# Transformer block: attention, recurrent and pooling mixers, gated feed-forward, final norm

A Trainium2 kernel in Tile, and a series of changes to it. Each change is traced through the code, then its result is given.

The kernel runs 256 tokens through a normalised input projection, eight attention heads, a gated linear recurrence, a windowed pooling branch, a gated merge, a gated feed-forward and a final norm. Weights arrive by DMA in staging tiles; the scalar and vector engines split each into a high and a low F32R part, and TensorE sums the products of the parts in PSUM. The feed-forward first builds a list `line` of `Piece` objects; `run` then traces them in order, splitting up to `LOOK` pieces ahead and calling each piece's `post` functions after its matmuls. Each feed-forward group multiplies seven prepared forms in `hs` with four weight tiles and collects the sums in `bank` tiles. Tile's dependency tracking on tiles and slots orders the engines; no semaphore is written by hand.

## The inputs

The reference program's inputs, by name, type and shape:

~~~text
x: float32 [1, 256, 2048]
g_mix: float32 [1, 2048]
w_in: float32 [1, 2048, 12296]
b_forget: float32 [1, 8]
conv_w: float32 [1, 4, 1024]
conv_b: float32 [1, 1024]
w_rg: float32 [1, 8, 128, 128]
b_rg: float32 [1, 1024]
w_ig: float32 [1, 8, 128, 128]
b_ig: float32 [1, 1024]
lru_lambda: float32 [1, 1024]
w_pool: float32 [1, 4, 256, 256]
pool_scale: float32 [1, 1024]
w_branch_rnn: float32 [1, 1024, 2048]
w_branch_attn: float32 [1, 1024, 2048]
w_branch_pool: float32 [1, 1024, 2048]
w_out: float32 [1, 2048, 2048]
g_ffn: float32 [1, 2048]
w_ffn_in: float32 [1, 2048, 11264]
w_ffn_out: float32 [1, 5632, 2048]
g_final: float32 [2048]
~~~

## The kernel

This version passes the check below.

~~~python
from contextlib import ExitStack
import concourse.bass as bass
import concourse.tile as tile
from concourse import mybir
from concourse._compat import with_exitstack
F32 = mybir.dt.float32
F32R = mybir.dt.float32r
AF = mybir.ActivationFunctionType
ALU = mybir.AluOpType
P = 128
T = 256
D = 2048
KD = D // P
DB = 1024
KB = DB // P
H = 8
FF = 5632
NF = FF // P
EPS = 1e-6
WIN = (2, 4, 8, 16)
PADW = 16
VB = 344
RAW = 2 * 3 * VB
MASKED = -1e30
KNORM = 10
GATES = (2, 2, 2, 4)
CHUNKS = (4, 4, 4, 4, 4, 2)
SLOTS = (1, 1, 1, 1, 1, 2)
PLAIN = ()
LOOK = 3
LEAD = 8
RAW2 = 4
WARM = 8
AHEAD = 200
GM, GF, CW, CB, BR, BI, LM, PS, BF, GL = 0, 16, 32, 64, 72, 80, 88, 96, 104, 112
NV = 128
@with_exitstack
def block_kernel(ctx: ExitStack, tc: tile.TileContext, xT, vec,
                 wvf, wqk, wxy, wpi, wgate, wri, wpool, wbr, wout, wffi, wffo, out):
    nc = tc.nc
    V, S, G, PE = nc.vector, nc.scalar, nc.gpsimd, nc.tensor
    const = ctx.enter_context(tc.tile_pool(name="const", bufs=1))
    hl_p = ctx.enter_context(tc.tile_pool(name="hl", bufs=4))
    acc_p = tc.alloc_tile_pool(name="acc", bufs=4, space=bass.MemoryType.PSUM)
    aux_p = tc.alloc_tile_pool(name="aux", bufs=4, space=bass.MemoryType.PSUM)
    sm = ctx.enter_context(tc.tile_pool(name="sm", bufs=2))
    raw_p = tc.alloc_tile_pool(name="raw", bufs=3, side="right")
    def acc():
        return acc_p.tile([P, 512], F32, name="acc")
    def aux(dt=F32):
        return aux_p.tile([P, 512], dt, name="aux")
    def load(src, n):
        r = raw_p.tile([P, RAW], F32, name="raw")
        nc.sync.dma_start(r[:, :n], src)
        return r
    def split(r, a, n):
        hi = hl_p.tile([P, RAW // 2], F32R, name="whi")
        lo = hl_p.tile([P, RAW // 2], F32R, name="wlo")
        with tc.high_priority(offset=AHEAD):
            S.copy(hi[:, :n], r[:, a:a + n])
            V.tensor_sub(lo[:, :n], r[:, a:a + n], hi[:, :n].bitcast(F32))
        return hi, lo
    def pieces(src, n, parts):
        r = load(src, parts * n)
        return [split(r, i * n, n) for i in range(parts)]
    def mm_t(ps, hi, lo, rhs, nk, first, last):
        for k in range(nk):
            w = slice(k * P, (k + 1) * P)
            PE.matmul(ps, lhsT=hi[:, w], rhs=rhs(k), start=first and k == 0, stop=False)
            PE.matmul(ps[:, :T], lhsT=lo[:, w], rhs=rhs(k)[:, :T], start=False,
                      stop=last and k == nk - 1)
    def mm_n(ps, hi, lo, rhs, nk, first, last):
        for k in range(nk):
            w = slice(k * P, (k + 1) * P)
            o = ps[:, :T]
            PE.matmul(o, lhsT=hi[:, w], rhs=rhs(k)[:, :T], start=first and k == 0, stop=False)
            PE.matmul(o, lhsT=hi[:, w], rhs=rhs(k)[:, T:], start=False, stop=False)
            PE.matmul(o, lhsT=lo[:, w], rhs=rhs(k)[:, :T], start=False, stop=last and k == nk - 1)
    def evac_t(ps, dst, scale=1.0):
        tmp = sm.tile([P, T], F32, name="evt")
        with tc.high_priority(offset=AHEAD):
            if scale == 1.0:
                S.copy(tmp, ps[:, T:])
                V.tensor_add(dst, ps[:, :T], tmp)
            else:
                S.activation(tmp, ps[:, T:], AF.Copy, scale=scale)
                V.scalar_tensor_tensor(dst, ps[:, :T], scale, tmp, ALU.mult, ALU.add)
    def proj_t(src, rhs, bank=None):
        ps = acc() if bank is None else bank
        for i, (hi, lo) in enumerate(pieces(src, 1024, 2)):
            mm_t(ps, hi, lo, lambda k, i=i: rhs(i * 8 + k), 8, i == 0, i == 1)
        return ps
    vecs = const.tile([P, NV], F32, name="vecs")
    x_p = ctx.enter_context(tc.tile_pool(name="x", bufs=1))
    xt = x_p.tile([P, KD, T], F32, name="xt")
    hT_p = tc.alloc_tile_pool(name="hT", bufs=1)
    hT = hT_p.tile([P, KD, 2 * T], F32R, name="hT")
    yB_p = tc.alloc_tile_pool(name="yB", bufs=1)
    yB = yB_p.tile([P, KB, 2 * T], F32R, name="yB")
    at_p = tc.alloc_tile_pool(name="attn", bufs=2)
    vhl = at_p.tile([P, 2, 2, DB], F32R, name="vhl", bufs=1)
    st_p = tc.alloc_tile_pool(name="start", bufs=1)
    nc.sync.dma_start(vecs, vec)
    ones = const.tile([P, P], F32, name="ones")
    G.memset(ones, 1.0)
    part = st_p.tile([P, T], F32, name="part")
    warm = aux()
    for _ in range(WARM):
        PE.matmul(warm[:, :P], lhsT=ones, rhs=ones, start=True, stop=True)
    def prepare_x(k):
        g_ = vecs[:, GM + k:GM + k + 1]
        with tc.high_priority(offset=AHEAD):
            S.activation(hT[:, k, :T], xt[:, k, :], AF.Copy, scale=g_)
            V.scalar_tensor_tensor(hT[:, k, T:], xt[:, k, :], g_, hT[:, k, :T].bitcast(F32),
                                   ALU.mult, ALU.subtract)
        sq = part
        if k:
            sq = st_p.tile([P, T], F32, name="sq", bufs=2)
        S.square(sq, xt[:, k, :])
        if k:
            G.tensor_add(part, part, sq)
    def rsqrt_mean(dst, ss, n, pool, nm):
        ms = pool.tile([P, n], F32, name=nm[0])
        rt = pool.tile([P, n], F32, name=nm[1])
        r0 = pool.tile([P, n], F32, name="nr", bufs=1)
        for i, part in enumerate(ss):
            w = n // len(ss)
            V.tensor_scalar(ms[:, i * w:(i + 1) * w], part, 1.0 / D, EPS, ALU.mult, ALU.add)
        S.sqrt(rt, ms)
        V.reciprocal(r0, rt)
        V.tensor_mul(rt, r0, r0)
        V.tensor_mul(rt, rt, ms)
        V.tensor_scalar(rt, rt, -0.5, 1.5, ALU.mult, ALU.add)
        if dst is None:
            return r0, rt
        V.tensor_mul(dst, r0, rt)
    def rhs_h(k):
        return hT[:, k, :]
    def log_sigmoid(dst, z, n, nm):
        ab = const.tile([P, n], F32, name=nm + "ab")
        w = const.tile([P, n], F32, name=nm + "w")
        a = const.tile([P, n], F32, name=nm + "a")
        V.scalar_tensor_tensor(ab, z, -1.0, z, ALU.mult, ALU.max)
        S.activation(ab, ab, AF.Exp, scale=-1.0)
        V.tensor_scalar_add(w, ab, 2.0)
        V.reciprocal(w, w)
        V.tensor_mul(ab, ab, w)
        V.tensor_mul(w, ab, ab)
        V.tensor_scalar_mul(a, w, 1.0 / 17.0)
        for c in (15, 13, 11, 9, 7, 5, 3):
            V.scalar_tensor_tensor(a, a, 1.0 / c, w, ALU.add, ALU.mult)
        V.scalar_tensor_tensor(a, a, 1.0, ab, ALU.add, ALU.mult)
        V.tensor_scalar_min(w, z, 0.0)
        V.scalar_tensor_tensor(dst, a, -2.0, w, ALU.mult, ALU.add)
    ident_f = at_p.tile([P, P], F32, name="ident_f", bufs=1)
    ident = const.tile([P, P], F32R, name="ident")
    G.memset(ident_f, 0.0)
    G.affine_select(out=ident_f, in_=ident_f, compare_op=ALU.not_equal, fill=1.0, base=0,
                    pattern=[[-1, P]], channel_multiplier=1)
    G.tensor_copy(ident, ident_f)
    mask = at_p.tile([P, 3 * P], F32, name="mask", bufs=1)
    G.memset(mask, 0.0)
    for c in (0, 2):
        G.affine_select(out=mask[:, c * P:(c + 1) * P], in_=mask[:, c * P:(c + 1) * P],
                        compare_op=ALU.is_ge, fill=MASKED, base=0, pattern=[[-1, P]],
                        channel_multiplier=1)
    tri = at_p.tile([P, 2, T], F32, name="tri", bufs=1)
    G.memset(tri, 1.0)
    for t in range(2):
        G.affine_select(out=tri[:, t, :], in_=tri[:, t, :], compare_op=ALU.is_ge, fill=0.0,
                        base=-t * P, pattern=[[1, T]], channel_multiplier=-1)
    LF = at_p.tile([P, H, T], F32R, name="LF", bufs=1)
    RF = at_p.tile([P, H, T], F32R, name="RF", bufs=1)
    for o, v, first in ((LF, -1.0, 64), (RF, 1.0, 0)):
        G.memset(o.bitcast(F32), 0.0)
        for base in (-first, -first - 32):
            G.affine_select(out=o, in_=o, compare_op=ALU.not_equal, fill=v, base=base,
                            pattern=[[-1, H], [0, T]], channel_multiplier=1)
    ps = [[(acc if j < 2 else aux)() for _ in range(2)] for j in range(3)]
    rcol = const.tile([P, 2], F32, name="rcol")
    def stats():
        pss = aux()
        PE.matmul(pss[:, :T], lhsT=ones, rhs=part, start=True, stop=True)
        for t in range(2):
            PE.matmul(pss[:, T + t:T + t + 1], lhsT=part[:, t * P:(t + 1) * P], rhs=ones[:, :1],
                      start=True, stop=True)
        Rall = st_p.tile([P, T + 2], F32, name="Rall")
        rsqrt_mean(Rall, [pss[:, :T + 2]], T + 2, st_p, ("r1ms", "r1rt"))
        G.tensor_copy(rcol, Rall[:, T:])
        return Rall[:, :T]
    def normalise(k):
        g_ = vecs[:, GM + k:GM + k + 1]
        xn = st_p.tile([P, T], F32, name="xn", bufs=2)
        G.tensor_mul(xn, xt[:, k, :], Rrow)
        S.activation(hT[:, k, :T], xn, AF.Copy, scale=g_)
        V.scalar_tensor_tensor(hT[:, k, T:], xn, g_, hT[:, k, :T].bitcast(F32), ALU.mult, ALU.subtract)
    W3 = 3 * VB
    loaded = normal = 0
    for k in range(0, KD, 2):
        r = raw_p.tile([P, RAW], F32, name="raw")
        for c in range(2):
            ahead = k + c if k < 2 else min(KD - 1, 2 * k + c)
            new = range(loaded, ahead + 1)
            for kx in new:
                nc.sync.dma_start(xt[:, kx, :], xT[:, kx, :])
            loaded = max(loaded, ahead + 1)
            step = W3 if k + c else VB
            for a in range(c * W3, (c + 1) * W3, step):
                nc.sync.dma_start(r[:, a:a + step], wvf[k // 2, :, a:a + step])
            for kx in new:
                prepare_x(kx)
        if k == KNORM:
            Rrow = stats()
        for c in range(2):
            step = W3 if k + c else VB
            for a in range(0, W3, step):
                hi, lo = split(r, c * W3 + a, step)
                for j in range(a // VB, (a + step) // VB):
                    w = slice(j * VB - a, (j + 1) * VB - a)
                    for t in range(2):
                        xh = hT[:, k + c, t * P:(t + 1) * P]
                        xl = hT[:, k + c, T + t * P:T + (t + 1) * P]
                        o = ps[j][t][:, :VB]
                        PE.matmul(o, lhsT=xh, rhs=hi[:, w], start=k + c == 0, stop=False)
                        PE.matmul(o, lhsT=xh, rhs=lo[:, w], start=False, stop=False)
                        PE.matmul(o, lhsT=xl, rhs=hi[:, w], start=False, stop=k + c == KD - 1)
        if k >= KNORM:
            for kx in range(normal, min(normal + 4, k + 2) if k < KD - 2 else KD):
                normalise(kx)
                normal = kx + 1
    psq = proj_t(wqk[0], rhs_h, aux())
    st_p.release()
    s2 = const.tile([P, KB], F32, name="s2")
    log_sigmoid(s2, vecs[:, LM:LM + KB], KB, "lm")
    V.tensor_scalar_mul(s2, s2, -4.0)
    fl = const.tile([P, 2, H], F32, name="fl")
    for j in range(3):
        n = VB if j < 2 else DB - 2 * VB
        for t in range(2):
            cs = slice(j * VB, j * VB + n)
            S.activation(vhl[:, t, 0, cs], ps[j][t][:, :n], AF.Copy, scale=rcol[:, t:t + 1])
            V.scalar_tensor_tensor(vhl[:, t, 1, cs], ps[j][t][:, :n], rcol[:, t:t + 1],
                                   vhl[:, t, 0, cs].bitcast(F32), ALU.mult, ALU.subtract)
            if j == 2:
                V.scalar_tensor_tensor(fl[:, t, :], ps[j][t][:, n:n + H], rcol[:, t:t + 1],
                                       vecs[:, BF:BF + H], ALU.mult, ALU.add)
    def qk_proj(h, s, ps=None):
        if ps is None:
            ps = proj_t(wqk[2 * h + s], rhs_h)
        a = at_p.tile([P, T], F32, name="qka")
        evac_t(ps, a, 1.0 if s else float(P) ** -0.5)
        hl = at_p.tile([P, 2 * T], F32R, name=f"qk{s}")
        S.copy(hl[:, :T], a)
        V.tensor_sub(hl[:, T:], a, hl[:, :T].bitcast(F32))
        return hl
    off = (0, P)
    def scores(h, q, k):
        sc = aux()
        for t in range(2):
            n = (t + 1) * P
            o = sc[:, off[t]:off[t] + n]
            tq = slice(t * P, (t + 1) * P)
            tl = slice(T + t * P, T + (t + 1) * P)
            PE.matmul(o, lhsT=q[:, tq], rhs=k[:, :n], start=True, stop=False)
            PE.matmul(o, lhsT=q[:, tq], rhs=k[:, T:T + n], start=False, stop=False)
            PE.matmul(o, lhsT=q[:, tl], rhs=k[:, :n], start=False, stop=False)
            PE.matmul(o, lhsT=LF[:, h, tq], rhs=RF[:, h, :n], start=False, stop=True)
        ns = at_p.tile([P, 3 * P], F32, name="ns")
        st = at_p.tile([P, 8], F32, name="st")
        ph = at_p.tile([P, 3 * P], F32R, name="ph")
        pl = at_p.tile([P, 3 * P], F32R, name="pl")
        for t in range(2):
            c = slice(off[t], off[t] + (t + 1) * P)
            V.tensor_tensor_reduce(out=ns[:, c], in0=sc[:, c], in1=mask[:, c], scale=-1.0,
                                   scalar=3e38, op0=ALU.add, op1=ALU.min, accum_out=st[:, t:t + 1])
            S.activation(ns[:, c], ns[:, c], AF.Exp, bias=st[:, t:t + 1], scale=-1.0,
                         accum_out=st[:, 2 + t:3 + t])
        V.reciprocal(st[:, 4:6], st[:, 2:4])
        for t in range(2):
            c = slice(off[t], off[t] + (t + 1) * P)
            S.activation(ph[:, c], ns[:, c], AF.Copy, scale=st[:, 4 + t:5 + t])
            V.scalar_tensor_tensor(pl[:, c], ns[:, c], st[:, 4 + t:5 + t], ph[:, c].bitcast(F32),
                                   ALU.mult, ALU.subtract)
        return ph, pl
    def transposed(ph, pl):
        pT = []
        for nm, src in (("pTh", ph), ("pTl", pl)):
            tp = aux(F32R)
            for d in range(3):
                PE.transpose(tp[:, d * P:(d + 1) * P], src[:, d * P:(d + 1) * P], ident)
            dst = at_p.tile([P, 3 * P], F32R, name=nm)
            if nm == "pTh":
                S.copy(dst, tp[:, :3 * P].bitcast(F32))
            else:
                V.tensor_copy(dst, tp[:, :3 * P].bitcast(F32))
            pT.append(dst)
        return pT
    def values(h, pT):
        po = aux()
        hc = slice(h * P, (h + 1) * P)
        for t in range(2):
            o = po[:, t * P:T]
            c = slice(2 * t * P, (2 * t + 2 - t) * P)
            PE.matmul(o, lhsT=vhl[:, t, 0, hc], rhs=pT[0][:, c], start=t == 0, stop=False)
            PE.matmul(o, lhsT=vhl[:, t, 0, hc], rhs=pT[1][:, c], start=False, stop=False)
            PE.matmul(o, lhsT=vhl[:, t, 1, hc], rhs=pT[0][:, c], start=False, stop=t == 1)
        S.copy(yB[:, h, :T], po[:, :T])
        V.tensor_sub(yB[:, h, T:], po[:, :T], yB[:, h, :T].bitcast(F32))
    q, k = qk_proj(0, 0, psq), qk_proj(0, 1)
    ls = at_p.tile([P, 2, P], F32, name="ls", bufs=1)
    G.memset(ls, 0.0)
    lsv = const.tile([P, 2, H], F32, name="lsv")
    log_sigmoid(lsv.rearrange("p a b -> p (a b)"), fl.rearrange("p a b -> p (a b)"), 2 * H, "fg")
    for c in range(0, P, 32):
        G.tensor_copy(ls[:, :, c:c + H], lsv)
    psf = aux()
    for t in range(2):
        PE.matmul(psf[:, :T], lhsT=ls[:, t, :], rhs=tri[:, t, :], start=t == 0, stop=t == 1)
    FT = at_p.tile([P, 1, T], F32R, name="FT", bufs=1)
    S.copy(FT[:, 0, :], psf[:, :T])
    for c in (32, 96):
        V.tensor_sub(FT[c:c + 32, 0, :], psf[c:c + 32, :T], FT[c:c + 32, 0, :].bitcast(F32))
    S.copy(LF[0:64], FT[0:64].bitcast(F32).broadcast_to([64, H, T]))
    S.copy(RF[64:P], FT[64:P].bitcast(F32).broadcast_to([64, H, T]))
    prev = None
    for h in range(H):
        nq = qk_proj(h + 1, 0) if h + 1 < H else None
        if prev is not None:
            values(h - 1, prev)
        p = scores(h, q, k)
        nk = qk_proj(h + 1, 1) if h + 1 < H else None
        prev = transposed(*p)
        q, k = nq, nk
    values(H - 1, prev)
    at_p.release()
    yAC_p = tc.alloc_tile_pool(name="yAC", bufs=1)
    yA = yAC_p.tile([P, KB, 2 * T], F32R, name="yA")
    yC = yAC_p.tile([P, KB, 2 * T], F32R, name="yC")
    sg_p = tc.alloc_tile_pool(name="sig", bufs=9)
    mx_p = tc.alloc_tile_pool(name="mix", bufs=1)
    def lru_in(g):
        px = mx_p.tile([P, 2, PADW + T], F32, name="px")
        py = mx_p.tile([P, 2, T], F32, name="py")
        G.memset(px[:, :, :PADW], 0.0)
        for s, dst in ((0, px[:, :, PADW:]), (1, py)):
            for b in range(2):
                ps = proj_t(wxy[2 * (2 * g + b) + s], rhs_h)
                evac_t(ps, dst[:, b, :])
            if s == 0:
                u = mx_p.tile([P, 2, T], F32, name="u")
                for b in range(2):
                    n = 2 * g + b
                    S.activation(u[:, b, :], px[:, b, PADW:], AF.Identity,
                                 scale=vecs[:, CW + 24 + n:CW + 25 + n],
                                 bias=vecs[:, CB + n:CB + n + 1])
                    for w in range(3):
                        V.scalar_tensor_tensor(u[:, b, :], px[:, b, PADW - 3 + w:PADW - 3 + w + T],
                                               vecs[:, CW + w * 8 + n:CW + w * 8 + n + 1], u[:, b, :],
                                               ALU.mult, ALU.add)
                uh = mx_p.tile([P, 2, T], F32R, name="uh")
                ul = mx_p.tile([P, 2, T], F32R, name="ul")
                S.copy(uh, u)
                V.tensor_sub(ul, u, uh.bitcast(F32))
        ga = mx_p.tile([P, 2, T], F32, name="ga")
        S.square(ga, py)
        S.activation(ga, ga, AF.Copy, scale=0.044715, bias=1.0)
        G.tensor_mul(ga, ga, py)
        S.activation(ga, ga, AF.Tanh, scale=0.7978845608028654)
        V.scalar_tensor_tensor(ga, ga, 1.0, py, ALU.add, ALU.mult)
        return u, uh, ul, ga
    def lru_out(g, u, uh, ul, ga):
        rg = mx_p.tile([P, 2, PADW + T], F32, name="rg")[:, :, :T]
        ig = mx_p.tile([P, 2, PADW + T], F32, name="ig")[:, :, :T]
        (hi, lo), = pieces(wri[g], 512, 1)
        for b in range(2):
            n = 2 * g + b
            ps = aux()
            for s in range(2):
                o = ps[:, s * T:(s + 1) * T]
                w = slice((2 * s + b) * P, (2 * s + b + 1) * P)
                PE.matmul(o, lhsT=hi[:, w], rhs=uh[:, b, :], start=True, stop=False)
                PE.matmul(o, lhsT=hi[:, w], rhs=ul[:, b, :], start=False, stop=False)
                PE.matmul(o, lhsT=lo[:, w], rhs=uh[:, b, :], start=False, stop=True)
            S.activation(rg[:, b, :], ps[:, :T], AF.Sigmoid, bias=vecs[:, BR + n:BR + n + 1])
            S.activation(ig[:, b, :], ps[:, T:], AF.Sigmoid, bias=vecs[:, BI + n:BI + n + 1])
        rc = mx_p.tile([P, 2, T], F32, name="rc")
        av = mx_p.tile([P, 2, T], F32, name="av")
        for b in range(2):
            n = 2 * g + b
            S.activation(rg[:, b, :], rg[:, b, :], AF.Tanh, scale=s2[:, n:n + 1])
            S.activation(rc[:, b, :], rg[:, b, :], AF.Copy, bias=1.0)
            V.reciprocal(rc[:, b, :], rc[:, b, :])
        V.scalar_tensor_tensor(rg, rg, 2.0, rc, ALU.mult, ALU.mult)
        S.activation(av, rg, AF.Copy, scale=-1.0, bias=1.0)
        V.scalar_tensor_tensor(rc, av, 1.0, rg, ALU.add, ALU.mult)
        S.sqrt(rc, rc)
        G.tensor_mul(ig, ig, u)
        V.tensor_mul(rc, rc, ig)
        for b in range(2):
            V.tensor_tensor_scan(rg[:, b, :], av[:, b, :], rc[:, b, :], 0.0, ALU.mult, ALU.add)
        V.scalar_tensor_tensor(rg, rg, 0.5, ga, ALU.mult, ALU.mult)
        cs = slice(2 * g, 2 * g + 2)
        S.copy(yA[:, cs, :T], rg)
        V.tensor_sub(yA[:, cs, T:], rg, yA[:, cs, :T].bitcast(F32))
    inv = const.tile([P, 4, PADW], F32, name="inv")
    for g, w in enumerate(WIN):
        G.memset(inv[:, g, :], 1.0 / w)
        for t in range(w - 1):
            G.memset(inv[:, g, t:t + 1], 1.0 / (t + 1))
    def pool_in(g):
        w = WIN[g]
        pin = mx_p.tile([P, 2, PADW + T], F32, name="pin")
        G.memset(pin[:, :, :PADW], 0.0)
        for b in range(2):
            ps = proj_t(wpi[2 * g + b], rhs_h)
            evac_t(ps, pin[:, b, PADW:])
        cur, sh, first = pin, 1, 1
        while sh < w:
            nxt = mx_p.tile([P, 2, PADW + T], F32, name="lev0" if sh in (1, 4) else "lev1")
            G.tensor_add(nxt[:, :, first:], cur[:, :, first:], cur[:, :, first - sh:PADW + T - sh])
            cur, sh = nxt, sh * 2
            first += sh
        for b in range(2):
            G.tensor_mul(cur[:, b, PADW:2 * PADW], cur[:, b, PADW:2 * PADW], inv[:, g, :])
        V.tensor_sub(cur[:, :, PADW:2 * PADW], cur[:, :, PADW:2 * PADW], pin[:, :, PADW:2 * PADW])
        V.scalar_tensor_tensor(cur[:, :, 2 * PADW:], cur[:, :, 2 * PADW:], 1.0 / w,
                               pin[:, :, 2 * PADW:], ALU.mult, ALU.subtract)
        mh = mx_p.tile([P, 2, T], F32R, name="uh")
        ml = mx_p.tile([P, 2, T], F32R, name="ul")
        S.copy(mh, cur[:, :, PADW:])
        V.tensor_sub(ml, cur[:, :, PADW:], mh.bitcast(F32))
        return mh, ml
    def pool_out(g, mh, ml):
        (hi, lo), = pieces(wpool[g], 512, 1)
        ps = aux()
        for d in range(2):
            o = ps[:, d * T:(d + 1) * T]
            for c in range(2):
                w_ = slice(c * T + d * P, c * T + (d + 1) * P)
                PE.matmul(o, lhsT=hi[:, w_], rhs=mh[:, c, :], start=c == 0, stop=False)
                PE.matmul(o, lhsT=hi[:, w_], rhs=ml[:, c, :], start=False, stop=False)
                PE.matmul(o, lhsT=lo[:, w_], rhs=mh[:, c, :], start=False, stop=c == 1)
        for d in range(2):
            n = 2 * g + d
            o = ps[:, d * T:(d + 1) * T]
            sc_ = vecs[:, PS + n:PS + n + 1]
            S.activation(yC[:, n, :T], o, AF.Copy, scale=sc_)
            V.scalar_tensor_tensor(yC[:, n, T:], o, sc_, yC[:, n, :T].bitcast(F32), ALU.mult,
                                   ALU.subtract)
    def gate(n):
        ps = proj_t(wgate[n], rhs_h)
        a = sg_p.tile([P, T], F32, name="sig")
        evac_t(ps, a)
        S.activation(a, a, AF.Sigmoid)
        sigs[n] = a
    sigs = {}
    lru = pool = None
    for g in range(4):
        got = lru_in(g)
        if g:
            pool_out(g - 1, *pool)
        lru = got
        pool = pool_in(g)
        lru_out(g, *lru)
        for i in range(GATES[g]):
            gate(len(sigs))
            if g == 3 and i == 1:
                pool_out(3, *pool)
    mx_p.release()
    mT_p = tc.alloc_tile_pool(name="mT", bufs=1, side="right")
    mT = mT_p.tile([P, KD, 2 * T], F32R, name="mT")
    for m in range(KD):
        r3 = load(wbr[m, :, 0:2048], 2048)
        r1 = load(wbr[m, :, 2048:3072], 1024)
        tot = sm.tile([P, T], F32, name="t0")
        for b, y in enumerate((yB, yC, yA)):
            hi, lo = split(r3, b * 1024, 1024) if b < 2 else split(r1, 0, 1024)
            ps = acc()
            mm_t(ps, hi, lo, lambda k, y=y: y[:, k, :], KB, True, True)
            o = tot if b == 0 else sm.tile([P, T], F32, name="t1")
            evac_t(ps, o)
            with tc.high_priority(offset=AHEAD):
                V.tensor_mul(o, o, sigs[3 * m + b])
                if b:
                    (G if b == 1 else V).tensor_add(tot, tot, o)
        with tc.high_priority(offset=AHEAD):
            S.copy(mT[:, m, :T], tot)
            V.tensor_sub(mT[:, m, T:], tot, mT[:, m, :T].bitcast(F32))
        for _ in range(3):
            if len(sigs) < 3 * KD:
                gate(len(sigs))
    sg_p.release()
    yAC_p.release()
    yB_p.release()
    hT_p.release()
    hs_p = tc.alloc_tile_pool(name="hs", bufs=1)
    hs = hs_p.tile([P, KB, 7, 2, P], F32R, name="hs")
    raw2_p = tc.alloc_tile_pool(name="raw2", bufs=1)
    raws = [raw2_p.tile([P, 2048], F32, name=f"raw2{i}") for i in range(RAW2)]
    hg_p = tc.alloc_tile_pool(name="hg", bufs=1)
    def scaled(m, name, bufs):
        h = hg_p.tile([P, T], F32, name=name, bufs=bufs)
        S.activation(h, xt[:, m, :], AF.Copy, scale=vecs[:, GF + m:GF + m + 1])
        return h.rearrange("p (a b) -> p a b", a=2)
    def squares(m, sacc):
        if m == 0:
            S.square(sacc, xt[:, 0, :])
        else:
            sq = sm.tile([P, T], F32, name="t1")
            S.square(sq, xt[:, m, :])
            G.tensor_add(sacc, sacc, sq)
    def forms(k, first, src):
        n = src.shape[1]
        S.copy(hs[:, k, first:first + n, 0, :], src)
        V.tensor_sub(hs[:, k, first:first + n, 1, :], src, hs[:, k, first:first + n, 0, :].bitcast(F32))
    class Weights:
        def __init__(self, load, lead=0):
            self.load, self.lead, self.uses, self.first = load, lead, 0, None
    class Piece:
        def __init__(self, src, mm, uses, pre=(), done=(), post=()):
            self.src, self.mm, self.uses = src, mm, uses
            self.pre, self.done, self.post = list(pre), list(done), list(post)
            for w in uses:
                w.uses += 1
                if w.first is None:
                    w.first = len(line)
                    todo.append(w)
            line.append(self)
    line, todo = [], []
    def fill():
        while raws and todo:
            w = todo.pop(0)
            w.tile = raws.pop(0)
            w.load(w.tile)
    def split_piece(p, ahead):
        for f in p.pre:
            f()
        hi = hl_p.tile([P, RAW // 2], F32R, name="whi")[:, :1024]
        lo = hl_p.tile([P, RAW // 2], F32R, name="wlo")[:, :1024]
        w = p.src()
        if len(w.shape) == 3:
            hi, lo = halves(hi), halves(lo)
        with tc.high_priority(offset=ahead):
            S.copy(hi, w)
            V.tensor_sub(lo, w, hi.bitcast(F32))
        for f in p.done:
            f()
        for w in p.uses:
            w.uses -= 1
            if not w.uses:
                raws.append(w.tile)
        fill()
        p.parts = hi, lo
    def run():
        n = 0
        for i, p in enumerate(line):
            while n < len(line) and n <= i + LOOK:
                split_piece(line[n], AHEAD if n <= LOOK else 0)
                n += 1
            p.mm(*p.parts)
            for f in p.post:
                f()
    def halves(r):
        return r.rearrange("p (j c) -> p j c", j=2)
    def block(i, s, h):
        return wffi[4 * i:4 * i + 4].rearrange("(j s) p (h c) -> s h p j c", s=2, h=2)[s, h]
    class Group:
        def __init__(self, i):
            def load(s, h):
                return lambda r: nc.sync.dma_start(halves(r), block(i, s, h))
            def load_sum(r):
                load(1, 0)(r)
                G.dma_start(halves(r), block(i, 1, 1), accum_op=ALU.add)
            self.i, self.bank = i, {}
            self.b11 = Weights(load(0, 0))
            if i in PLAIN:
                self.x = Weights(load(1, 0))
            else:
                self.x = Weights(load_sum, LEAD)
            self.b21 = Weights(load(0, 1))
            self.b22 = Weights(load(1, 1))
        def place(self, c):
            if c not in self.bank:
                self.bank[c] = acc_p.tile([P, T], F32, name="bank")
            return self.bank[c]
    def product(g, w, form, c, start, pre=None, done=None, post=None, more=()):
        for h in range(2):
            def mm(hi, lo, h=h):
                o = g.place(c)
                for part, v in ((0, hi), (1, hi), (0, lo)):
                    for j in range(4):
                        PE.matmul(o, lhsT=hs[:, 4 * h + j, form, part, :], rhs=v[:, :, j * P:(j + 1) * P],
                                  start=start and h == 0 and part == 0 and v is hi and j == 0,
                                  stop=h == 1 and v is lo and j == 3, skip_group_check=True)
            Piece(lambda h=h: halves(w.tile)[:, :, h * 512:(h + 1) * 512], mm, [w, *more],
                  [pre] if pre and h == 0 else [], [done] if done and h else [],
                  [post] if post and h else [])
    def tmp(nm):
        return ft_p.tile([P, T], F32, name=nm)
    def gated(t, a, up, g):
        V.scalar_tensor_tensor(a, up, r2[:, t:t + 1], g, ALU.mult, ALU.mult)
    def first(g):
        if g.i in PLAIN:
            both(g, g.b11, (("A", 0, True), ("C", 4, True)), lambda: copy(g, "m1", "A"))
        else:
            product(g, g.b11, 0, "A", True, post=lambda: copy(g, "m1", "A"))
    def copy(g, name, c):
        g.m1 = tmp(name)
        S.copy(g.m1, g.bank[c])
    def both(g, w, todo_, post):
        for h in range(2):
            def mm(hi, lo, h=h):
                for c, form, start in todo_:
                    o = g.place(c)
                    for part, v in ((0, hi), (1, hi), (0, lo)):
                        for j in range(4):
                            PE.matmul(o, lhsT=hs[:, 4 * h + j, form, part, :],
                                      rhs=v[:, :, j * P:(j + 1) * P],
                                      start=start and h == 0 and part == 0 and v is hi and j == 0,
                                      stop=h == 1 and v is lo and j == 3, skip_group_check=True)
            Piece(lambda h=h: halves(w.tile)[:, :, h * 512:(h + 1) * 512], mm, [w], [], [],
                  [post] if h else [])
    def plain(g, nxt, slot, mid):
        def half(c):
            t = sm.tile([P, T], F32, name="t0" if c == "" else "evt")
            V.tensor_sub(t, g.m1, g.bank["C" + c])
            return t
        def gates():
            g.g0 = sm.tile([P, T], F32, name="t1")
            S.activation(g.g0, g.bank["A"], AF.Silu, scale=r2[:, 0:1])
            g.d = half("")
            V.tensor_add(g.d, g.d, g.bank["B"])
            S.activation(g.d, g.d, AF.Silu, scale=r2[:, 1:2])
        def ups():
            u = half("u")
            g.u1 = tmp("u1")
            V.tensor_add(g.u1, u, g.bank["Bu"])
            gated(1, g.u1, g.u1, g.d)
            g.m1 = tmp("m1")
            gated(0, g.m1, g.bank["Au"], g.g0)
        mid()
        slot(0)
        both(g, g.b21, (("A", 1, False), ("B", 2, True)), gates)
        slot(1)
        both(g, g.x, (("Au", 0, True), ("Cu", 4, True)), lambda: copy(g, "m1", "Au"))
        slot(2)
        if nxt is not None:
            first(nxt)
        both(g, g.b22, (("Au", 1, False), ("Bu", 2, True)), ups)
        slot(3)
    def group(g, nxt, slot, mid):
        def q2():
            V.tensor_add(g.x.tile, g.x.tile, g.b11.tile)
        def d():
            g.d = sm.tile([P, T], F32, name="t0")
            V.tensor_sub(g.d, g.m1, g.bank["B"])
        def silu0():
            g.g0 = sm.tile([P, T], F32, name="t1")
            S.activation(g.g0, g.bank["A"], AF.Silu, scale=r2[:, 0:1])
        def q4():
            G.dma_start(g.b21.tile, g.x.tile, accum_op=ALU.add)
        def q1():
            V.tensor_sub(g.b11.tile, g.x.tile, g.b22.tile)
        def s():
            s_ = sm.tile([P, T], F32, name="evt")
            V.tensor_sub(s_, g.bank["B"], g.m1)
            g.u1 = tmp("u1")
            V.tensor_sub(g.u1, s_, g.bank["C"])
        def up0():
            V.tensor_sub(g.m1, g.bank["B"], g.m1)
            gated(0, g.m1, g.m1, g.g0)
        def end():
            V.tensor_add(g.d, g.d, g.bank["C"])
            S.activation(g.d, g.d, AF.Silu, scale=r2[:, 1:2])
            gated(1, g.u1, g.u1, g.d)
        product(g, g.x, 4, "C", True)
        slot(0)
        product(g, g.x, 5, "B", True, pre=q2, post=d, more=[g.b11])
        mid()
        product(g, g.b21, 1, "A", False, done=q4, post=silu0, more=[g.x])
        slot(1)
        product(g, g.b11, 3, "B", False, pre=q1, post=s, more=[g.x, g.b22])
        if nxt is not None:
            first(nxt)
        slot(2)
        product(g, g.b22, 6, "B", False, post=up0)
        product(g, g.b21, 2, "C", False, post=end)
        slot(3)
    def turn(g, c, f):
        if f == 0:
            acts[c] = act_p.tile([P, 2 * max(CHUNKS), 2 * T], F32R, name="act")
        act = acts[c]
        tp = aux_p.tile([P, 2, T], F32, name="turn")
        for j in range(2):
            for t, a in enumerate((g.m1, g.u1)):
                PE.transpose(tp[:, j, t * P:(t + 1) * P], a[:, j * P:(j + 1) * P], ident.bitcast(F32))
        S.copy(act[:, f:f + 2, :T], tp)
        V.tensor_sub(act[:, f:f + 2, T:], tp, act[:, f:f + 2, :T].bitcast(F32))
    last = KD - 1
    acts, norm3 = {}, {}
    def down(c):
        n, n0, final = 2 * CHUNKS[c], 2 * sum(CHUNKS[:c]), c == len(CHUNKS) - 1
        per = 16 // n
        n_mm = per // 2
        def load(m):
            return lambda r: nc.sync.dma_start(
                r.rearrange("p (m c) -> p m c", m=per),
                wffo[m:m + per, :, n0 * P:(n0 + n) * P].rearrange("m p c -> p m c"))
        def products(m, hi, lo):
            if final and m == last:
                for t in range(2):
                    PE.matmul(norm3["ps"][t], lhsT=s3acc[:, t * P:(t + 1) * P], rhs=ones[:, :1],
                              start=True, stop=False)
            ps = out_p.tile([P, T], F32, name="obank")
            mm_n(ps, hi, lo, lambda k: acts[c][:, k, :], n, True, True)
            V.tensor_add(xt[:, m, :], xt[:, m, :], ps)
            if final:
                if m < last:
                    squares(m, s3acc)
                else:
                    S.square(norm3["sq"], xt[:, m, :])
                S.activation(xt[:, m, :], xt[:, m, :], AF.Copy, scale=vecs[:, GL + m:GL + m + 1])
                if m == last // 2:
                    S.sqrt(rcol3, s3acc[:, :2])
        for m in range(0, KD, per):
            w = Weights(load(m))
            for h in range(2):
                def mm(hi, lo, m=m + h * n_mm):
                    for b in range(n_mm):
                        cs = slice(b * n * P, (b + 1) * n * P)
                        products(m + b, hi[:, cs], lo[:, cs])
                yield lambda w=w, h=h, mm=mm: Piece(lambda: w.tile[:, h * 1024:(h + 1) * 1024], mm, [w])
    def behind(f):
        line[-1].post.append(f)
    r2 = const.tile([P, 2], F32, name="r2")
    def stats():
        pss = [aux_p.tile([P, 2, T], F32, name="turn")[:, 0, :1] for _ in range(2)]
        for t in range(2):
            PE.matmul(pss[t], lhsT=s2acc[:, t * P:(t + 1) * P], rhs=ones[:, :1], start=True, stop=True)
        r2a, r2b = rsqrt_mean(None, pss, 2, const, ("r2ms", "r2rt"))
        V.tensor_mul(r2, r2a, r2b)
    owner = [(c, i) for c, n in enumerate(CHUNKS) for i in range(n)]
    queue = []
    nxt = Group(0)
    first(nxt)
    for i, (c, at) in enumerate(owner):
        g, prev = nxt, (g if i else None)
        nxt = Group(i + 1) if i + 1 < len(owner) else None
        def slot(k):
            n = SLOTS[c] if c < len(SLOTS) else 1
            if nxt is None and k == 3:
                return
            for _ in range(n):
                if queue:
                    queue.pop(0)()
        def mid():
            if prev is None:
                behind(stats)
                return
            pc, pat = owner[i - 1]
            behind(lambda a=(prev, pc, 2 * pat): turn(*a))
            if pc != c:
                queue.extend(down(pc))
        (plain if i in PLAIN else group)(g, nxt, slot, mid)
    while queue:
        queue.pop(0)()
    def ending():
        turn(g, len(CHUNKS) - 1, 2 * at)
        norm3["ps"] = [aux_p.tile([P, 2, T], F32, name="turn")[:, 0, :1] for _ in range(2)]
        norm3["sq"] = sm.tile([P, T], F32, name="evt")
    behind(ending)
    for f in list(down(len(CHUNKS) - 1)):
        f()
    todo.sort(key=lambda w: w.first - w.lead)
    s2acc = const.tile([P, T], F32, name="sacc")
    for m in range(KD):
        ps = proj_t(wout[m], lambda k: mT[:, k, :])
        o = sm.tile([P, T], F32, name="t0")
        evac_t(ps, o)
        k = m % KB
        with tc.high_priority(offset=AHEAD):
            V.tensor_add(xt[:, m, :], xt[:, m, :], o)
            hm = scaled(m, "hm", 2)
            if m < KB:
                c = hg_p.tile([P, 1, P], F32, name="hd")
                V.tensor_sub(c[:, 0, :], hm[:, 0, :], hm[:, 1, :])
                forms(k, 0, hm[:, :1, :])
                forms(k, 4, c)
            else:
                h0 = scaled(k, "h0", 1)
                c = hg_p.tile([P, 3, P], F32, name="hc")
                V.tensor_sub(c[:, 0, :], h0[:, 1, :], hm[:, 1, :])
                V.tensor_sub(c[:, 1, :], h0[:, 0, :], c[:, 0, :])
                V.tensor_sub(c[:, 2, :], hm[:, 0, :], c[:, 1, :])
                forms(k, 1, hm)
                forms(k, 3, c[:, :1, :])
                forms(k, 5, c[:, 1:, :])
        squares(m, s2acc)
        if m == KD - 5:
            fill()
    hg_p.release()
    mT_p.release()
    aux_p.release()
    acc_p.release()
    acc_p = tc.alloc_tile_pool(name="bank", bufs=4, space=bass.MemoryType.PSUM, reuse_waits="tile")
    out_p = tc.alloc_tile_pool(name="obank", bufs=2, space=bass.MemoryType.PSUM, reuse_waits="tile")
    aux_p = tc.alloc_tile_pool(name="turn", bufs=2, space=bass.MemoryType.PSUM, reuse_waits="tile")
    act_p = tc.alloc_tile_pool(name="act", bufs=2, side="right")
    ft_p = tc.alloc_tile_pool(name="ft", bufs=2)
    raws += [raw_p.tile([P, RAW], F32, name="raw")[:, :2048] for _ in range(3)]
    s3acc = const.tile([P, T], F32, name="sacc")
    rcol3 = const.tile([P, 2], F32, name="rcol3")
    fill()
    run()
    pss, sq = norm3["ps"], norm3["sq"]
    for t in range(2):
        tq = slice(t * P, (t + 1) * P)
        PE.matmul(pss[t], lhsT=sq[:, tq], rhs=ones[:, :1], start=False, stop=True)
    f0, f1 = rsqrt_mean(None, pss, 2, const, ("r3ms", "r3rt"))
    diag = sm.tile([P, T], F32, name="t0")
    R3 = aux_p.tile([P, 2 * T], F32, name="turn")
    for t in range(2):
        tq = slice(t * P, (t + 1) * P)
        V.tensor_scalar(diag[:, tq], ident.bitcast(F32), f0[:, t:t + 1], f1[:, t:t + 1], ALU.mult,
                        ALU.mult)
        PE.matmul(R3[:, tq], lhsT=ones, rhs=diag[:, tq], start=True, stop=True)
    for m in range(KD):
        V.tensor_mul(xt[:, m, :], xt[:, m, :], R3[:, :T])
        first = {0: 0, last: last}.get(m, m - 1)
        if m % 2 == 0 or m == last:
            (nc.sync if m % 4 else S).dma_start(out[:, first:m + 1, :], xt[:, first:m + 1, :])
    ft_p.release()
    act_p.release()
    raw2_p.release()
    hs_p.release()
    raw_p.release()
    aux_p.release()
    out_p.release()
    acc_p.release()
def _blocks(w, k):
    n = w.shape[1] // P
    return w.reshape(k, P, n, P).transpose(2, 1, 0, 3).reshape(n, P, k * P)
def kernel(**inputs):
    import numpy as np
    import concourse.bacc as _bacc
    from concourse.bass_utils import run_bass_kernel_spmd as _run
    a = {k: np.asarray(v) for k, v in inputs.items()}
    x = a["x"].reshape(T, D)
    w = a["w_in"].reshape(D, -1)
    def cols(name):
        return a[name].reshape(-1, P).T
    def pair(p, q):
        s = np.stack([p, q], axis=1)
        return s.reshape(-1, *s.shape[2:])
    vec = np.concatenate([
        cols("g_mix"), cols("g_ffn"), cols("conv_w"), cols("conv_b"), cols("b_rg"), cols("b_ig"),
        cols("lru_lambda"), cols("pool_scale"),
        np.broadcast_to(a["b_forget"].reshape(1, H), (P, H)), cols("g_final")], axis=1)
    V0, F0, G0 = 4 * DB, 5 * DB, 6 * DB + H
    wvf = w[:, V0:F0 + H].reshape(8, 2, P, 3 * VB).transpose(0, 2, 1, 3).reshape(8, P, RAW)
    sec = [_blocks(w[:, i * DB:(i + 1) * DB], KD) for i in range(4)]
    gate = [_blocks(w[:, G0 + i * D:G0 + (i + 1) * D], KD) for i in range(3)]
    rg = np.stack([a["w_rg"].reshape(8, P, P), a["w_ig"].reshape(8, P, P)])
    up = _blocks(a["w_ffn_in"].reshape(D, 2 * FF), KD)
    lay = {
        "xT": x.T.reshape(KD, P, T).transpose(1, 0, 2),
        "vec": vec,
        "wvf": wvf,
        "wqk": pair(sec[2], sec[3]),
        "wxy": pair(sec[0], sec[1]),
        "wpi": _blocks(w[:, F0 + H:G0], KD),
        "wgate": np.stack([gate[1], gate[2], gate[0]], axis=1).reshape(-1, P, D),
        "wri": rg.reshape(2, 4, 2, P, P).transpose(1, 3, 0, 2, 4).reshape(4, P, 512),
        "wpool": a["w_pool"].reshape(4, 2, P, T).transpose(0, 2, 1, 3).reshape(4, P, 512),
        "wbr": np.concatenate([_blocks(a[f"w_branch_{n}"].reshape(DB, D), KB)
                               for n in ("attn", "pool", "rnn")], axis=2),
        "wout": _blocks(a["w_out"].reshape(D, D), KD),
        "wffi": pair(up[:NF], up[NF:]),
        "wffo": _blocks(a["w_ffn_out"].reshape(FF, D), NF),
    }
    nc = _bacc.Bacc("TRN2", target_bir_lowering=False, num_devices=1)
    arrays, args = {}, []
    for name, v in lay.items():
        v = np.ascontiguousarray(v)
        arrays[f"in_{name}"] = v
        args.append(nc.dram_tensor(f"in_{name}", v.shape, mybir.dt.from_np(v.dtype),
                                   kind="ExternalInput").ap())
    args.append(nc.dram_tensor("out_0", (P, KD, T), F32, kind="ExternalOutput").ap())
    with tile.TileContext(nc) as tc:
        block_kernel(tc, *args)
    r = _run(nc, [arrays], core_ids=[0])
    got = r.results[0]["out_0"]
    return np.ascontiguousarray(got.transpose(2, 1, 0).reshape(1, T, D))
~~~

## The check

Each version is built for the chip and then run in the instruction-level simulator with its race detector on. The run must end, and the outputs must be finite and agree with the reference within bounds. A version can fail by a data race (a PSUM bank conflict among them), a semaphore race, a deadlock, NaN or inf, wrong values, a read of memory that it has not written, or a refusal by the build. The simulator fills memory that was never written with NaN and refuses most reads of bytes that still belong to an earlier tile. Tile gives a tile its slot at its first write; tiles of one tag take their slots in the order in which the code first writes them, while other ready work may be reordered; a deadlock over slots is found when the kernel is built.

## Change 1, to the kernel above

~~~diff
--- before.py
+++ after.py
@@ -802,8 +802,8 @@
     mT_p.release()
     aux_p.release()
     acc_p.release()
-    acc_p = tc.alloc_tile_pool(name="bank", bufs=4, space=bass.MemoryType.PSUM, reuse_waits="tile")
-    out_p = tc.alloc_tile_pool(name="obank", bufs=2, space=bass.MemoryType.PSUM, reuse_waits="tile")
+    acc_p = tc.alloc_tile_pool(name="bank", bufs=6, space=bass.MemoryType.PSUM, reuse_waits="tile")
+    out_p = tc.alloc_tile_pool(name="obank", bufs=4, space=bass.MemoryType.PSUM, reuse_waits="tile")
     aux_p = tc.alloc_tile_pool(name="turn", bufs=2, space=bass.MemoryType.PSUM, reuse_waits="tile")
     act_p = tc.alloc_tile_pool(name="act", bufs=2, side="right")
     ft_p = tc.alloc_tile_pool(name="ft", bufs=2)
~~~

The change raises the PSUM pool `bank` from four to six buffers and `obank` from two to four, leaving `turn` at two. Two things are to be checked: whether the buffers of `bank`, `obank` and `turn` together fit in the eight PSUM banks, and whether no matmul with `start=True` clears written-bits that an open sum in another tile still needs.

`place` requests `acc_p.tile([P, T], F32, name="bank")`, which is 256 × 4 bytes, or 1 KiB per partition. Tile pads a PSUM tile to a whole bank, so six buffers of this one tag take six banks. An `obank` tile has the same shape, so four buffers take four banks. A `turn` tile is `[P, 2, T]`, exactly 2 KiB, and two take two banks. The Trainium skill's PSUM page gives eight banks per partition. `aux_p.release()` and `acc_p.release()` stand just above, so all eight are free beforehand. After `bank`, 8 − 6 = 2 remain, while `obank` asks for 4; the three pools together ask for 12.

Each tile has a bank to itself, and each sum in `product` has a single starting matmul, at `h == 0 and part == 0 and v is hi and j == 0`. A start clears bits only in the bank it writes, so no other tile's sum is touched. That place holds, but the pools cannot be laid out: `out_p` is the first pool without room, and the build stops there.

Verdict: the build refuses it.

Result: the version was refused by the build.

~~~text
ValueError: Not enough space for pool "obank" with 8 kb per partition, max_allocated=0 in MemoryType.PSUM. There was 2 banks left
  Pool allocated at kernel.py:806
  line 890, in kernel: block_kernel(tc, *args)
~~~

## Change 2, to the kernel above

~~~diff
--- before.py
+++ after.py
@@ -26,7 +26,6 @@
 GATES = (2, 2, 2, 4)
 CHUNKS = (4, 4, 4, 4, 4, 2)
 SLOTS = (1, 1, 1, 1, 1, 2)
-PLAIN = ()
 LOOK = 3
 LEAD = 8
 RAW2 = 4
@@ -573,10 +572,7 @@
                 G.dma_start(halves(r), block(i, 1, 1), accum_op=ALU.add)
             self.i, self.bank = i, {}
             self.b11 = Weights(load(0, 0))
-            if i in PLAIN:
-                self.x = Weights(load(1, 0))
-            else:
-                self.x = Weights(load_sum, LEAD)
+            self.x = Weights(load_sum, LEAD)
             self.b21 = Weights(load(0, 1))
             self.b22 = Weights(load(1, 1))
         def place(self, c):
@@ -600,54 +596,10 @@
     def gated(t, a, up, g):
         V.scalar_tensor_tensor(a, up, r2[:, t:t + 1], g, ALU.mult, ALU.mult)
     def first(g):
-        if g.i in PLAIN:
-            both(g, g.b11, (("A", 0, True), ("C", 4, True)), lambda: copy(g, "m1", "A"))
-        else:
-            product(g, g.b11, 0, "A", True, post=lambda: copy(g, "m1", "A"))
-    def copy(g, name, c):
-        g.m1 = tmp(name)
-        S.copy(g.m1, g.bank[c])
-    def both(g, w, todo_, post):
-        for h in range(2):
-            def mm(hi, lo, h=h):
-                for c, form, start in todo_:
-                    o = g.place(c)
-                    for part, v in ((0, hi), (1, hi), (0, lo)):
-                        for j in range(4):
-                            PE.matmul(o, lhsT=hs[:, 4 * h + j, form, part, :],
-                                      rhs=v[:, :, j * P:(j + 1) * P],
-                                      start=start and h == 0 and part == 0 and v is hi and j == 0,
-                                      stop=h == 1 and v is lo and j == 3, skip_group_check=True)
-            Piece(lambda h=h: halves(w.tile)[:, :, h * 512:(h + 1) * 512], mm, [w], [], [],
-                  [post] if h else [])
-    def plain(g, nxt, slot, mid):
-        def half(c):
-            t = sm.tile([P, T], F32, name="t0" if c == "" else "evt")
-            V.tensor_sub(t, g.m1, g.bank["C" + c])
-            return t
-        def gates():
-            g.g0 = sm.tile([P, T], F32, name="t1")
-            S.activation(g.g0, g.bank["A"], AF.Silu, scale=r2[:, 0:1])
-            g.d = half("")
-            V.tensor_add(g.d, g.d, g.bank["B"])
-            S.activation(g.d, g.d, AF.Silu, scale=r2[:, 1:2])
-        def ups():
-            u = half("u")
-            g.u1 = tmp("u1")
-            V.tensor_add(g.u1, u, g.bank["Bu"])
-            gated(1, g.u1, g.u1, g.d)
+        def copy():
             g.m1 = tmp("m1")
-            gated(0, g.m1, g.bank["Au"], g.g0)
-        mid()
-        slot(0)
-        both(g, g.b21, (("A", 1, False), ("B", 2, True)), gates)
-        slot(1)
-        both(g, g.x, (("Au", 0, True), ("Cu", 4, True)), lambda: copy(g, "m1", "Au"))
-        slot(2)
-        if nxt is not None:
-            first(nxt)
-        both(g, g.b22, (("Au", 1, False), ("Bu", 2, True)), ups)
-        slot(3)
+            S.copy(g.m1, g.bank["A"])
+        product(g, g.b11, 0, "A", True, post=copy)
     def group(g, nxt, slot, mid):
         def q2():
             V.tensor_add(g.x.tile, g.x.tile, g.b11.tile)
@@ -761,7 +713,7 @@
             behind(lambda a=(prev, pc, 2 * pat): turn(*a))
             if pc != c:
                 queue.extend(down(pc))
-        (plain if i in PLAIN else group)(g, nxt, slot, mid)
+        group(g, nxt, slot, mid)
     while queue:
         queue.pop(0)()
     def ending():
@@ -802,8 +754,8 @@
     mT_p.release()
     aux_p.release()
     acc_p.release()
-    acc_p = tc.alloc_tile_pool(name="bank", bufs=4, space=bass.MemoryType.PSUM, reuse_waits="tile")
-    out_p = tc.alloc_tile_pool(name="obank", bufs=2, space=bass.MemoryType.PSUM, reuse_waits="tile")
+    acc_p = tc.alloc_tile_pool(name="bank", bufs=6, space=bass.MemoryType.PSUM, reuse_waits="tile")
+    out_p = tc.alloc_tile_pool(name="obank", bufs=4, space=bass.MemoryType.PSUM, reuse_waits="tile")
     aux_p = tc.alloc_tile_pool(name="turn", bufs=2, space=bass.MemoryType.PSUM, reuse_waits="tile")
     act_p = tc.alloc_tile_pool(name="act", bufs=2, side="right")
     ft_p = tc.alloc_tile_pool(name="ft", bufs=2)
~~~

The change removes the `PLAIN` path, makes `copy` a closure inside `first`, and gives the PSUM pools `bank` and `obank` six and four buffers. Two things are to be checked: whether each group's `m1` receives bank `A` before later products add to it, and whether `bank`, `obank` and `turn` fit in PSUM without one tile's `start=True` disturbing another's open sum.

`first` now passes `post=copy`, and `product` attaches it with `[post] if post and h else []`, so it hangs on the second half only. `run` calls `p.mm(*p.parts)` and then the posts. `S.copy(g.m1, g.bank["A"])` is therefore traced after the 2 × 12 matmuls of form 0, and ahead of the pieces of `product(g, g.b21, 1, "A", False, ...)`, which come later in `line`. Tile makes those writes wait for the read. `g` is the argument of `first`, so every closure keeps its own group. This place holds.

`bank` and `obank` tiles are `[P, T]` in F32, 1 KiB each, padded to one 2 KiB bank; `turn` tiles fill a bank. The pools ask for 6, 4 and 2 banks, 12 in all, of the eight that PSUM has. One bank per tile would keep every `start=True` away from other sums. The layout itself fails: `bank` leaves 2 banks and `out_p` needs 4, so the build refuses that pool.

Verdict: the build refuses it.

Result: the version was refused by the build.

~~~text
ValueError: Not enough space for pool "obank" with 8 kb per partition, max_allocated=0 in MemoryType.PSUM. There was 2 banks left
  Pool allocated at kernel.py:758
  line 842, in kernel: block_kernel(tc, *args)
~~~

## Change 3, to the kernel above

~~~diff
--- before.py
+++ after.py
@@ -26,7 +26,6 @@
 GATES = (2, 2, 2, 4)
 CHUNKS = (4, 4, 4, 4, 4, 2)
 SLOTS = (1, 1, 1, 1, 1, 2)
-PLAIN = ()
 LOOK = 3
 LEAD = 8
 RAW2 = 4
@@ -498,10 +497,7 @@
     raw2_p = tc.alloc_tile_pool(name="raw2", bufs=1)
     raws = [raw2_p.tile([P, 2048], F32, name=f"raw2{i}") for i in range(RAW2)]
     hg_p = tc.alloc_tile_pool(name="hg", bufs=1)
-    def scaled(m, name, bufs):
-        h = hg_p.tile([P, T], F32, name=name, bufs=bufs)
-        S.activation(h, xt[:, m, :], AF.Copy, scale=vecs[:, GF + m:GF + m + 1])
-        return h.rearrange("p (a b) -> p a b", a=2)
+    hg = hg_p.tile([P, KB, T], F32, name="hg")
     def squares(m, sacc):
         if m == 0:
             S.square(sacc, xt[:, 0, :])
@@ -573,10 +569,7 @@
                 G.dma_start(halves(r), block(i, 1, 1), accum_op=ALU.add)
             self.i, self.bank = i, {}
             self.b11 = Weights(load(0, 0))
-            if i in PLAIN:
-                self.x = Weights(load(1, 0))
-            else:
-                self.x = Weights(load_sum, LEAD)
+            self.x = Weights(load_sum, LEAD)
             self.b21 = Weights(load(0, 1))
             self.b22 = Weights(load(1, 1))
         def place(self, c):
@@ -600,54 +593,10 @@
     def gated(t, a, up, g):
         V.scalar_tensor_tensor(a, up, r2[:, t:t + 1], g, ALU.mult, ALU.mult)
     def first(g):
-        if g.i in PLAIN:
-            both(g, g.b11, (("A", 0, True), ("C", 4, True)), lambda: copy(g, "m1", "A"))
-        else:
-            product(g, g.b11, 0, "A", True, post=lambda: copy(g, "m1", "A"))
-    def copy(g, name, c):
-        g.m1 = tmp(name)
-        S.copy(g.m1, g.bank[c])
-    def both(g, w, todo_, post):
-        for h in range(2):
-            def mm(hi, lo, h=h):
-                for c, form, start in todo_:
-                    o = g.place(c)
-                    for part, v in ((0, hi), (1, hi), (0, lo)):
-                        for j in range(4):
-                            PE.matmul(o, lhsT=hs[:, 4 * h + j, form, part, :],
-                                      rhs=v[:, :, j * P:(j + 1) * P],
-                                      start=start and h == 0 and part == 0 and v is hi and j == 0,
-                                      stop=h == 1 and v is lo and j == 3, skip_group_check=True)
-            Piece(lambda h=h: halves(w.tile)[:, :, h * 512:(h + 1) * 512], mm, [w], [], [],
-                  [post] if h else [])
-    def plain(g, nxt, slot, mid):
-        def half(c):
-            t = sm.tile([P, T], F32, name="t0" if c == "" else "evt")
-            V.tensor_sub(t, g.m1, g.bank["C" + c])
-            return t
-        def gates():
-            g.g0 = sm.tile([P, T], F32, name="t1")
-            S.activation(g.g0, g.bank["A"], AF.Silu, scale=r2[:, 0:1])
-            g.d = half("")
-            V.tensor_add(g.d, g.d, g.bank["B"])
-            S.activation(g.d, g.d, AF.Silu, scale=r2[:, 1:2])
-        def ups():
-            u = half("u")
-            g.u1 = tmp("u1")
-            V.tensor_add(g.u1, u, g.bank["Bu"])
-            gated(1, g.u1, g.u1, g.d)
+        def copy():
             g.m1 = tmp("m1")
-            gated(0, g.m1, g.bank["Au"], g.g0)
-        mid()
-        slot(0)
-        both(g, g.b21, (("A", 1, False), ("B", 2, True)), gates)
-        slot(1)
-        both(g, g.x, (("Au", 0, True), ("Cu", 4, True)), lambda: copy(g, "m1", "Au"))
-        slot(2)
-        if nxt is not None:
-            first(nxt)
-        both(g, g.b22, (("Au", 1, False), ("Bu", 2, True)), ups)
-        slot(3)
+            S.copy(g.m1, g.bank["A"])
+        product(g, g.b11, 0, "A", True, post=copy)
     def group(g, nxt, slot, mid):
         def q2():
             V.tensor_add(g.x.tile, g.x.tile, g.b11.tile)
@@ -761,7 +710,7 @@
             behind(lambda a=(prev, pc, 2 * pat): turn(*a))
             if pc != c:
                 queue.extend(down(pc))
-        (plain if i in PLAIN else group)(g, nxt, slot, mid)
+        group(g, nxt, slot, mid)
     while queue:
         queue.pop(0)()
     def ending():
@@ -780,18 +729,20 @@
         k = m % KB
         with tc.high_priority(offset=AHEAD):
             V.tensor_add(xt[:, m, :], xt[:, m, :], o)
-            hm = scaled(m, "hm", 2)
+            hm = hg[:, k, :] if m < KB else hg_p.tile([P, T], F32, name="hm", bufs=2)
+            S.activation(hm, xt[:, m, :], AF.Copy, scale=vecs[:, GF + m:GF + m + 1])
+            hm = hm.rearrange("p (a b) -> p a b", a=2)
             if m < KB:
-                c = hg_p.tile([P, 1, P], F32, name="hd")
+                c = hg_p.tile([P, 1, P], F32, name="hd", bufs=2)
                 V.tensor_sub(c[:, 0, :], hm[:, 0, :], hm[:, 1, :])
                 forms(k, 0, hm[:, :1, :])
                 forms(k, 4, c)
             else:
-                h0 = scaled(k, "h0", 1)
-                c = hg_p.tile([P, 3, P], F32, name="hc")
-                V.tensor_sub(c[:, 0, :], h0[:, 1, :], hm[:, 1, :])
-                V.tensor_sub(c[:, 1, :], h0[:, 0, :], c[:, 0, :])
-                V.tensor_sub(c[:, 2, :], hm[:, 0, :], c[:, 1, :])
+                a11, a21, a12, a22 = hg[:, k, :P], hg[:, k, P:], hm[:, 0, :], hm[:, 1, :]
+                c = hg_p.tile([P, 3, P], F32, name="hc", bufs=2)
+                V.tensor_sub(c[:, 0, :], a21, a22)
+                V.tensor_sub(c[:, 1, :], a11, c[:, 0, :])
+                V.tensor_sub(c[:, 2, :], a12, c[:, 1, :])
                 forms(k, 1, hm)
                 forms(k, 3, c[:, :1, :])
                 forms(k, 5, c[:, 1:, :])
@@ -802,8 +753,8 @@
     mT_p.release()
     aux_p.release()
     acc_p.release()
-    acc_p = tc.alloc_tile_pool(name="bank", bufs=4, space=bass.MemoryType.PSUM, reuse_waits="tile")
-    out_p = tc.alloc_tile_pool(name="obank", bufs=2, space=bass.MemoryType.PSUM, reuse_waits="tile")
+    acc_p = tc.alloc_tile_pool(name="bank", bufs=6, space=bass.MemoryType.PSUM, reuse_waits="tile")
+    out_p = tc.alloc_tile_pool(name="obank", bufs=4, space=bass.MemoryType.PSUM, reuse_waits="tile")
     aux_p = tc.alloc_tile_pool(name="turn", bufs=2, space=bass.MemoryType.PSUM, reuse_waits="tile")
     act_p = tc.alloc_tile_pool(name="act", bufs=2, side="right")
     ft_p = tc.alloc_tile_pool(name="ft", bufs=2)
~~~

The change drops the `PLAIN` path, keeps the first eight scaled blocks in a new tile `hg` instead of recomputing them, and enlarges `bank` and `obank`. Two things are to be checked: whether the `hg` pool fits in SBUF beside `hs`, `raw2`, `mT` and the other open pools, and whether `bank`, `obank` and `turn` fit in PSUM with every open sum's written-bits intact.

The pool `hg` now holds `hg` at 8 × 256 × 4 bytes = 8 KiB, two `hm` of 1 KiB, two `hd` of 0.5 KiB and two `hc` of 1.5 KiB: 14 KiB per partition. Open beside it are `hl` (8 slots of 4128 bytes, 32.25 KiB), `raw` (3 × 8256 bytes, 24.19), `sm` (6), `x` (16), `mT` (32), `hs` (8 × 7 × 2 × 128 × 4 bytes, 56) and `raw2` (32). They sum to 198.44 KiB. `mT_p.release()` stands only after the loop that uses `hg`, so `mT` still counts. The Trainium skill's SBUF page gives about 208 KiB usable, which leaves 9.56 KiB before `const` is subtracted. The 14 KiB do not fit.

In PSUM, `bank` with 6 buffers, `obank` with 4 and `turn` with 2 need 12 one-bank slots out of 8. This is a second fault. `hg_p` is opened well ahead of `acc_p` and `out_p` with their new sizes, so the missing SBUF space under `hg` is met first and the build refuses it.

Verdict: the build refuses it.

Result: the version was refused by the build.

~~~text
ValueError: Not enough space for pool "hg" with 14 kb per partition, max_allocated=0 in MemoryType.SB. There was 5.96875 kb per partition left
  Pool allocated at kernel.py:499
  line 841, in kernel: block_kernel(tc, *args)
~~~

## Change 4, to the kernel above

~~~diff
--- before.py
+++ after.py
@@ -26,7 +26,6 @@
 GATES = (2, 2, 2, 4)
 CHUNKS = (4, 4, 4, 4, 4, 2)
 SLOTS = (1, 1, 1, 1, 1, 2)
-PLAIN = ()
 LOOK = 3
 LEAD = 8
 RAW2 = 4
@@ -40,11 +39,12 @@
     nc = tc.nc
     V, S, G, PE = nc.vector, nc.scalar, nc.gpsimd, nc.tensor
     const = ctx.enter_context(tc.tile_pool(name="const", bufs=1))
+    raw_p = ctx.enter_context(tc.tile_pool(name="raw", bufs=3))
     hl_p = ctx.enter_context(tc.tile_pool(name="hl", bufs=4))
-    acc_p = tc.alloc_tile_pool(name="acc", bufs=4, space=bass.MemoryType.PSUM)
-    aux_p = tc.alloc_tile_pool(name="aux", bufs=4, space=bass.MemoryType.PSUM)
+    acc_p = ctx.enter_context(tc.tile_pool(name="acc", bufs=4, space=bass.MemoryType.PSUM))
+    aux_p = ctx.enter_context(tc.tile_pool(name="aux", bufs=4, space=bass.MemoryType.PSUM))
+    hT_p = ctx.enter_context(tc.tile_pool(name="hT", bufs=1))
     sm = ctx.enter_context(tc.tile_pool(name="sm", bufs=2))
-    raw_p = tc.alloc_tile_pool(name="raw", bufs=3, side="right")
     def acc():
         return acc_p.tile([P, 512], F32, name="acc")
     def aux(dt=F32):
@@ -90,6 +90,7 @@
         for i, (hi, lo) in enumerate(pieces(src, 1024, 2)):
             mm_t(ps, hi, lo, lambda k, i=i: rhs(i * 8 + k), 8, i == 0, i == 1)
         return ps
+    hT = hT_p.tile([P, KD, 2 * T], F32R, name="hT")
     vecs = const.tile([P, NV], F32, name="vecs")
     x_p = ctx.enter_context(tc.tile_pool(name="x", bufs=1))
     xt = x_p.tile([P, KD, T], F32, name="xt")
@@ -573,10 +574,7 @@
                 G.dma_start(halves(r), block(i, 1, 1), accum_op=ALU.add)
             self.i, self.bank = i, {}
             self.b11 = Weights(load(0, 0))
-            if i in PLAIN:
-                self.x = Weights(load(1, 0))
-            else:
-                self.x = Weights(load_sum, LEAD)
+            self.x = Weights(load_sum, LEAD)
             self.b21 = Weights(load(0, 1))
             self.b22 = Weights(load(1, 1))
         def place(self, c):
@@ -600,54 +598,10 @@
     def gated(t, a, up, g):
         V.scalar_tensor_tensor(a, up, r2[:, t:t + 1], g, ALU.mult, ALU.mult)
     def first(g):
-        if g.i in PLAIN:
-            both(g, g.b11, (("A", 0, True), ("C", 4, True)), lambda: copy(g, "m1", "A"))
-        else:
-            product(g, g.b11, 0, "A", True, post=lambda: copy(g, "m1", "A"))
-    def copy(g, name, c):
-        g.m1 = tmp(name)
-        S.copy(g.m1, g.bank[c])
-    def both(g, w, todo_, post):
-        for h in range(2):
-            def mm(hi, lo, h=h):
-                for c, form, start in todo_:
-                    o = g.place(c)
-                    for part, v in ((0, hi), (1, hi), (0, lo)):
-                        for j in range(4):
-                            PE.matmul(o, lhsT=hs[:, 4 * h + j, form, part, :],
-                                      rhs=v[:, :, j * P:(j + 1) * P],
-                                      start=start and h == 0 and part == 0 and v is hi and j == 0,
-                                      stop=h == 1 and v is lo and j == 3, skip_group_check=True)
-            Piece(lambda h=h: halves(w.tile)[:, :, h * 512:(h + 1) * 512], mm, [w], [], [],
-                  [post] if h else [])
-    def plain(g, nxt, slot, mid):
-        def half(c):
-            t = sm.tile([P, T], F32, name="t0" if c == "" else "evt")
-            V.tensor_sub(t, g.m1, g.bank["C" + c])
-            return t
-        def gates():
-            g.g0 = sm.tile([P, T], F32, name="t1")
-            S.activation(g.g0, g.bank["A"], AF.Silu, scale=r2[:, 0:1])
-            g.d = half("")
-            V.tensor_add(g.d, g.d, g.bank["B"])
-            S.activation(g.d, g.d, AF.Silu, scale=r2[:, 1:2])
-        def ups():
-            u = half("u")
-            g.u1 = tmp("u1")
-            V.tensor_add(g.u1, u, g.bank["Bu"])
-            gated(1, g.u1, g.u1, g.d)
+        def copy():
             g.m1 = tmp("m1")
-            gated(0, g.m1, g.bank["Au"], g.g0)
-        mid()
-        slot(0)
-        both(g, g.b21, (("A", 1, False), ("B", 2, True)), gates)
-        slot(1)
-        both(g, g.x, (("Au", 0, True), ("Cu", 4, True)), lambda: copy(g, "m1", "Au"))
-        slot(2)
-        if nxt is not None:
-            first(nxt)
-        both(g, g.b22, (("Au", 1, False), ("Bu", 2, True)), ups)
-        slot(3)
+            S.copy(g.m1, g.bank["A"])
+        product(g, g.b11, 0, "A", True, post=copy)
     def group(g, nxt, slot, mid):
         def q2():
             V.tensor_add(g.x.tile, g.x.tile, g.b11.tile)
@@ -761,7 +715,7 @@
             behind(lambda a=(prev, pc, 2 * pat): turn(*a))
             if pc != c:
                 queue.extend(down(pc))
-        (plain if i in PLAIN else group)(g, nxt, slot, mid)
+        group(g, nxt, slot, mid)
     while queue:
         queue.pop(0)()
     def ending():
~~~

The change removes the `PLAIN` path, enters `raw_p`, `acc_p` and `aux_p` through `ctx`, and adds an earlier `hT` pool and tile while the later ones remain. Two things are to be checked: whether SBUF has room for every open pool with `hT` allocated twice, and whether the explicit `release()` calls agree with the pool order and with the release by `ctx`.

The added `hT` is `[P, KD, 2 * T]` in F32R: 16 × 512 × 4 bytes = 32 KiB per partition, in a pool that `ctx` keeps to the end. Beside `raw2` stand `hl` 32.25, `raw` 24.19, `sm` 6, `x` 16, `mT` 32, `hs` 56 and `raw2` 32 KiB, 198.44 in all. With the requested 32 KiB the sum is 230.44, above the roughly 208 usable. That would be a second fault.

`ctx` holds, in order, `const`, `raw`, `hl`, `acc`, `aux`, the first `hT`, `sm` and `x`. The line `aux_p.release()` below `mT_p.release()` closes the very pool that `ctx` holds; binding `aux_p` to `turn` afterwards does not take it out of `ctx`. `acc_p` and `raw_p` are closed by hand in the same way. At the end of `block_kernel`, `ctx` unwinds backwards: `x`, `sm` and the first `hT` are still open, and then `aux` is released a second time. The build stops on that release.

Verdict: the build refuses it.

Result: the version was refused by the build.

~~~text
AssertionError: Pool already released
  line 844, in kernel: block_kernel(tc, *args)
~~~
